# A change to a kernel

A Trainium2 kernel in Tile. Each change is traced through the code before it is run; then its result is given, and at the end why.

## The inputs

From the reference program:

~~~python
D_MODEL = 1024
BATCH = 1
SEQ = 512
DEPTH = 1
GRID_W = 64
CTX_LEN = 256
GLA_HEADS = 4
GLA_DK = 64
GLA_DV = 128
GLA_KEY = GLA_HEADS * GLA_DK
GLA_VAL = GLA_HEADS * GLA_DV
GLA_RANK = 16
GLA_CHUNK = 64
GATE_NORMALIZER = 16.0
POOL_WINDOWS = (2, 4, 8, 16)
POOL_GROUPS = 4
POOL_CH = 128
POOL_WIDTH = POOL_GROUPS * POOL_CH
N_BRANCHES = 2
N_EXPERTS = 16
D_EXPERT = 1024
EC_CAPACITY = 2
EPS = 1e-6
CTX_COLS = (GLA_KEY, GLA_VAL, GLA_RANK, GLA_RANK)
N_CTX_COLS = GLA_KEY + GLA_VAL + 2 * GLA_RANK
ALL_COLS = (N_CTX_COLS, GLA_KEY, GLA_VAL, POOL_WIDTH, N_BRANCHES * D_MODEL)
D_IN = N_CTX_COLS + GLA_KEY + GLA_VAL + POOL_WIDTH + N_BRANCHES * D_MODEL
DEPTH_2 = 2
HEAD_DIM = 64
ROPE_THETA = 10000.0
NORM_EPS = 1e-6
QUERY_BLOCK = 128
N_MEM = 256
SWA_HEADS = 8
SWA_KV_HEADS = 2
SWA_WINDOW = 128
NSA_HEADS = 8
NSA_KV_GROUPS = 2
NSA_CMP_BLOCK = 32
NSA_CMP_STRIDE = 16
NSA_SEL_BLOCK = 64
NSA_N_SEL = 16
NSA_WINDOW = 512
NSA_FORCE_BONUS = 1e4
MLA_HEADS = 8
N_BRANCH = 3
def setup_inputs(seed=0):
    out = dict(first_inputs(seed))
    for name, value in second_inputs(seed + 1).items():
        if name != "x":
            out[name + "_2"] = value
    return out
def setup_inputs(seed=0):
    import zlib
    import numpy as np
    out = dict(_drawn_inputs(seed))
    spreads = {}
    factors = {'ctx': 2.72,
     'c_ctx': 3.761,
     'norm1_g': 6.382,
     'norm2_g': 7.023,
     'b_decay': 6.935,
     'gla_norm_g': 8.0,
     'swa_sinks_2': 5.187,
     'nsa_pe_k_2': 8.0,
     'nsa_pe_v_2': 2.712,
     'mla_q_norm_2': 4.65,
     'mla_kv_norm_2': 2.802,
     'norm_xattn_2': 3.425}
    for name, (base, spread) in spreads.items():
        noise = np.random.default_rng([zlib.crc32(name.encode()), seed]).standard_normal(out[name].shape)
        drawn = base * np.exp(spread * noise) if base else spread * noise
        out[name] = jnp.asarray(drawn.astype(out[name].dtype))
    for name, factor in factors.items():
        out[name] = (out[name] * factor).astype(out[name].dtype)
    return out
~~~

## The kernel

This version passes the check below. Parts that the changes do not touch are left out, as marked.

~~~python
import concourse.bass as bass
import concourse.tile as tile
from concourse import mybir
F32 = mybir.dt.float32
F32R = mybir.dt.float32r
I32 = mybir.dt.int32
U8 = mybir.dt.uint8
AF = mybir.ActivationFunctionType
ALU = mybir.AluOpType
AX = mybir.AxisListType.X
P = 128
T = 512
NT = 4
CT = 256
D = 1024
ND = 8
EPS = 1e-6
NEG = -1e30
class Kern:
# ... lines 20 to 22 left out
    def bank(self, tag, bufs):
        return self.psum.tile([P, 512], F32, tag=tag, name=tag, bufs=bufs)
    def hi_lo(self, src, hi, lo, scale=None):
        nc = self.nc
        if scale is None:
            nc.scalar.copy(hi, src)
            nc.vector.tensor_tensor(lo, src, hi.bitcast(F32), op=ALU.subtract)
        else:
            nc.scalar.activation(hi, src, AF.Copy, scale=scale)
            nc.vector.scalar_tensor_tensor(lo, src, scale, hi.bitcast(F32), op0=ALU.mult, op1=ALU.subtract)
    def wraw(self, src, r0, nk, c0, C):
        raw = self.wp.tile([P, self.WR], F32, tag="wr", name="wr", bufs=self.WRB)
        raw = raw[:, :nk * C].rearrange("p (k c) -> p k c", c=C)
        self.nc.sync.dma_start(raw, src[r0:r0 + nk * P, c0:c0 + C].rearrange("(k p) c -> p k c", p=P))
        return raw
    def wtiles(self, nk, C):
        hi = self.wp.tile([P, self.WR], F32R, tag="wh", name="wh", bufs=self.WHB)
        lo = self.wp.tile([P, self.WR], F32R, tag="wl", name="wl", bufs=self.WHB)
        return tuple(t[:, :nk * C].rearrange("p (k c) -> p k c", c=C) for t in (hi, lo))
    def wload(self, src, r0, nk, c0, C):
        raw = self.wraw(src, r0, nk, c0, C)
        hi, lo = self.wtiles(nk, C)
        self.hi_lo(raw, hi, lo)
        return hi, lo
    def mm3(self, ps, w, x, ks, start=True, stop=True):
        nc = self.nc
        n = len(ks)
        for i, (kw, kx) in enumerate(ks):
# ... lines 51 to 53 left out
    def proj_T(self, ps, w, c, M, x, n0, N, nk, start=True, stop=True, k0=0):
        self.mm3(
            ps,
            tuple((lambda k, t=t: t[:, k, c:c + M]) for t in w),
            tuple((lambda k, t=t: t[:, k, n0:n0 + N]) for t in x),
            [(k, k0 + k) for k in range(nk)], start, stop,
        )
    def proj_tok(self, ps, w, c, C, x, n0, nk, start=True, stop=True, k0=0):
# ... lines 62 to 67 left out
            nc.tensor.matmul(ps, xl, wh, start=False, stop=stop and k == nk - 1)
    def sq_acc(self, acc, src, first, N):
        nc = self.nc
        if first:
            nc.scalar.activation(acc, src, AF.Square)
            return
        sq = self.sp.tile([P, 512], F32, tag="tm", name="sq", bufs=5)
        nc.scalar.activation(sq[:, :N], src, AF.Square)
# ... lines 76 to 90 stand in the diff
        for t in range(nt):
            tm = self.cp.tile([P, D], F32, tag="tm", name="tm", bufs=4)
            nc.scalar.dma_start(tm, src[t * P:(t + 1) * P, :])
            if t == 0:
                tms = []
            tms.append(tm)
        for k in range(ND):
            ps = self.bank("t", 2)
            for t in range(nt):
                nc.tensor.transpose(ps[:, t * P:(t + 1) * P], tms[t][:, k * P:(k + 1) * P], self.ident)
            (nc.scalar.copy if k % 2 else nc.vector.tensor_copy)(dst[:, k], ps[:, :ntok])
    def columns(self, name, parts):
        nc = self.nc
        n = sum(v.shape[0] // P for v in parts)
        rows = self.tmp("rows")[:, :P]
        cols = self.cst.tile([P, n], F32, name=name)
        r, offs = 0, []
        for v in parts:
            m = v.shape[0] // P
            nc.gpsimd.dma_start(rows[r:r + m, :], v.rearrange("(k p) -> k p", p=P))
            offs.append(r)
            r += m
        ps = self.bank(self.pst, 2)
        nc.tensor.transpose(ps[:, :n], rows[:n, :], self.ident[:n, :n])
        nc.vector.tensor_copy(cols, ps[:, :n])
        return cols, offs
    def run(self):
        tc, nc, a = self.tc, self.nc, self.a
        with tc.tile_pool(name="cst", bufs=1) as self.cst:
            cst = self.cst
            self.pst = "t"
            self.xT = cst.tile([P, ND, T], F32, name="xT")
            self.ident = self.const("k_ident")
            self.ones = cst.tile([P, P], F32, name="ones")
            nc.vector.memset(self.ones, 1.0)
            self.block1()
            self.block2()
    def const(self, name, dt=F32, pool=None):
        src = self.a[name]
        t = (pool or self.cst).tile(list(src.shape), dt, name=name)
        self.nc.gpsimd.dma_start(t, src)
        return t
    def block1(self):
        tc, nc, a = self.tc, self.nc, self.a
        self.WR, self.WRB, self.WHB = 1024, 3, 2
        with tc.tile_pool(name="wp1", bufs=1) as self.wp, tc.tile_pool(name="b1", bufs=1) as self.sp, tc.tile_pool(name="dr1", bufs=1, space=bass.MemoryType.DRAM) as self.dram:
            with tc.tile_pool(name="psA", bufs=1, space=bass.MemoryType.PSUM) as self.psum:
# ... lines 138 to 143 left out
        with tc.tile_pool(name="wpm", bufs=1) as self.wp, tc.tile_pool(name="moe", bufs=1) as self.sp:
            self.moe()
    def ada_first(self):
        nc, a, sp = self.nc, self.a, self.sp
        cc = sp.tile([P, 2, ND], F32, name="cc")
        th = sp.tile([P, 2, ND], F32, name="cth")
        for i, n in enumerate(("c", "c_ctx")):
            nc.scalar.activation(th[:, i], self.c1[n], AF.Tanh, scale=0.5)
# ... lines 152 to 156 left out
        for n in range(4):
            ps = self.bank("mm", 3)
            for q in range(4):
                if q % 2:
                    raw = self.wraw(w, q * 256, 2, n * 512, 512)
                else:
                    raw = self.cp.tile([P, 2, 512], F32, tag="aw", name="aw", bufs=3)
                    nc.sync.dma_start(raw, w[q * 256:q * 256 + 256, n * 512:n * 512 + 512].rearrange("(k p) c -> p k c", p=P))
                for i in range(2):
                    k = 2 * q + i
                    nc.tensor.matmul(ps[:2, :], cc[:, :, k], raw[:, i, :], start=k == 0, stop=k == ND - 1)
            nc.vector.tensor_copy(row[:, n * 512:(n + 1) * 512], ps[:2, :])
        ps = self.bank("t", 2)
        for m in range(16):
            nc.tensor.transpose(ps[:, 2 * m:2 * m + 2], row[:, m * P:(m + 1) * P], self.ident[:2, :2])
        ada = self.cst.tile([P, 2, 16], F32, name="ada01")
        b = self.c1["ada_b"][:, 0:16]
        for i in range(2):
            nc.vector.tensor_tensor(ada[:, i], ps[:, 0:32].rearrange("p (m i) -> p i m", i=2)[:, i], b, op=ALU.add)
        for i in range(2):
# ... lines 177 to 191 stand in the diff
                    nc.vector.tensor_scalar(acc, raw[:, i, :], self.cc[:, 0, k:k + 1], None, op0=ALU.mult)
                else:
                    nc.vector.scalar_tensor_tensor(acc, raw[:, i, :], self.cc[:, 0, k:k + 1], acc, op0=ALU.mult, op1=ALU.add)
        ps = self.bank("t", 2)
        for m in range(4):
            nc.tensor.matmul(ps[:, m:m + 1], acc[:, m * P:(m + 1) * P], self.ones[:, 0:1], start=True, stop=True)
        c = slice(4 * n, 4 * n + 4)
        nc.vector.tensor_tensor(self.ada[:, c], ps[:, 0:4], self.c1["ada_b"][:, 16 + 4 * n:20 + 4 * n], op=ALU.add)
        if n == 1:
            self.gt1 = self.ada[:, 0:8]
        if n == 7:
            ada = self.ada
            self.gt1, self.sh2, self.a2, self.gt2 = (ada[:, 8 * i:8 * i + 8] for i in range(4))
            nc.vector.scalar_tensor_tensor(self.a2, self.a2, 1.0, self.c1["norm2_g"], op0=ALU.add, op1=ALU.mult)
    def modulated(self, x, N, a, sh, hi, lo):
        nc, sp = self.nc, self.sp
        acc = sp.tile([P, 512], F32, tag="acc", name="acc", bufs=1)[:, :N]
        for k in range(ND):
            self.sq_acc(acc, x[:, k], k == 0, N)
        r = sp.tile([P, 512], F32, tag="rstd", name="rstd", bufs=1)[:, :N]
        self.rstd(acc, D, N, r)
        for k in range(ND):
            u = sp.tile([P, 512], F32, tag="tm", name="u", bufs=5)[:, :N]
            nc.vector.scalar_tensor_tensor(u, x[:, k], a[:, k:k + 1], r, op0=ALU.mult, op1=ALU.mult)
            nc.scalar.activation(hi[:, k], u, AF.Identity, bias=sh[:, k:k + 1])
            nc.vector.scalar_tensor_tensor(lo[:, k], u, sh[:, k:k + 1], hi[:, k].bitcast(F32), op0=ALU.add, op1=ALU.subtract)
    def mixer1(self):
        tc, nc, a, sp = self.tc, self.nc, self.a, self.sp
        hx = tuple(sp.tile([P, ND, T], F32R, name=f"hx{i}") for i in range(2))
# ... lines 221 to 226 stand in the diff
            kd = [gp.tile([P, T + CT], F32, name=f"kd{h}") for h in range(4)]
            rT = gp.tile([33, T + CT], F32, name="rT")
            nc.vector.memset(rT[32:33, :], 1.0)
            with tc.tile_pool(name="b1c", bufs=1, side="right") as cp:
                self.cp = cp
                x = cp.tile([P, ND, T], F32, name="x")
                cT = cp.tile([P, ND, CT], F32, name="cT")
                hc = tuple(cp.tile([P, ND, CT], F32R, name=f"hc{i}") for i in range(2))
# ... lines 235 to 237 left out
                self.modulated(x, T, ada[:, 0, 8:16], ada[:, 0, 0:8], *hx)
# ... lines 239 to 241 left out
                self.probe("h1", hx[0][:, 0].bitcast(F32))
                both = ((hx, 0, T), (hc, T, CT))
                w = self.wload(W, 0, ND, 768, 32)
                for x, o, N in both:
                    ps = self.bank("mm", 3)
                    self.proj_T(ps[:32, :N], w, 0, 32, x, 0, N, ND)
                    nc.vector.tensor_copy(rT[0:32, o:o + N], ps[:32, :N])
                for b in range(2):
                    w = self.wload(W, 0, ND, b * P, P)
                    for x, o, N in both:
                        ps = self.bank("mm", 3)
                        self.proj_T(ps[:, :N], w, 0, P, x, 0, N, ND)
                        for s in range(2):
                            src = ps[s * 64:s * 64 + 64, :N]
                            nc.scalar.copy(kd[2 * b + s][0:64, o:o + N], src)
                            nc.vector.tensor_copy(kd[2 * b + s][64:128, o:o + N], src)
                for c in range(2):
                    w = [self.wload(W, q * 512, 4, 256 + c * 256, 256) for q in range(2)]
                    for t in range(6):
                        x, n0 = (hx, t * P) if t < 4 else (hc, (t - 4) * P)
                        ps = self.bank("mm", 3)
                        for q in range(2):
                            self.proj_tok(ps[:, :256], w[q], 0, 256, x, n0, 4, start=q == 0, stop=q == 1, k0=4 * q)
                        (nc.scalar.copy if t % 2 else nc.vector.tensor_copy)(vt[:, t, c * 256:c * 256 + 256], ps[:, :256])
            with tc.tile_pool(name="gla", bufs=1) as gp:
                self.gla(gp, hx, kd, vt, rT, og)
                for c in range(ND):
                    for j in range(2):
                        w = self.wload(W, 0, ND, 2080 + j * D + c * P, P)
                        ps = self.bank("mm", 3)
                        self.proj_T(ps, w, 0, P, hx, 0, T, ND)
# ... lines 273 to 314 stand in the diff
        W = a["w_in"][0]
        NC, NX = T // 64, CT // 64
        upb = gp.tile([33, 512], F32, name="upb")
        nc.vector.memset(upb[0:32, :], 0.0)
        for d in range(2):
            nc.gpsimd.dma_start(upb[16 * d:16 * d + 16, 256 * d:256 * d + 256], a["w_decay_up"][0, d])
            nc.gpsimd.dma_start(upb[32:33, 256 * d:256 * d + 256], a["b_decay"][0, d:d + 1])
# ... lines 322 to 324 left out
        for d in range(2):
            nc.vector.tensor_copy(smask[:, d].rearrange("p (t c) -> p t c", c=P), sm[:, d].unsqueeze(1).to_broadcast([P, NT, P]))
        la = gp.tile([P, 6, 512], F32, name="la")
        for t in range(6):
            ps = self.bank("mm", 3)
            nc.tensor.matmul(ps, rT[:, t * P:(t + 1) * P], upb, start=True, stop=True)
            e = gp.tile([P, 512], F32, tag="E", name="e", bufs=2)
            nc.scalar.activation(e, ps, AF.Abs)
            nc.scalar.activation(e, e, AF.Exp, scale=-1.0)
            nc.scalar.activation(e, e, AF.Ln, bias=1.0)
# ... lines 335 to 338 left out
        for h in range(4):
            b, s = divmod(h, 2)
            if s == 0:
                w = self.wload(W, 0, ND, 800 + b * P, P)
                psq = self.bank("mm", 3)
                self.proj_T(psq, w, 0, P, hx, 0, T, ND)
                qs = []
                for s2 in range(2):
                    qd = gp.tile([P, T], F32, tag="qd", name="qd", bufs=2)
                    src = psq[s2 * 64:s2 * 64 + 64, :]
                    nc.scalar.activation(qd[0:64, :], src, AF.Copy, scale=0.125)
                    nc.vector.tensor_scalar(qd[64:128, :], src, 0.125, None, op0=ALU.mult)
                    qs.append(qd)
            qd = qs[s]
            hc = slice(h * P, h * P + P)
# ... lines 354 to 356 left out
            for o, n in ((0, NT), (T, 2)):
                N = n * P
# ... lines 359 to 365 left out
                B, E, M = big("B", 2)[:, :N], big("E", 2)[:, :N], big("M", 2)[:, :N]
                nc.scalar.copy(B, ps[:, :N])
                nc.scalar.activation(E, ps[:, :N], AF.Exp)
                B3, E3, M3 = (x.rearrange("p (n c) -> p n c", c=64) for x in (B, E, M))
                c0 = o // 64
                for d, last in ((0, 63), (1, 0)):
                    r = slice(64 * d, 64 * d + 64)
                    nc.vector.tensor_copy(dec[r, c0:c0 + 2 * n], E3[r, :, last])
                if o == 0:
                    nc.vector.tensor_tensor(q1, qd, E, op=ALU.mult)
                    for d, mid in ((0, 31), (1, 32)):
                        r = slice(64 * d, 64 * d + 64)
                        nc.vector.tensor_tensor(M3[r], B3[r], B3[r, :, mid:mid + 1].to_broadcast([64, 2 * n, 64]), op=ALU.subtract)
                    E = big("E", 2)[:, :N]
                    nc.scalar.activation(E, M, AF.Exp)
                    nc.vector.tensor_tensor(q2, qd, E, op=ALU.mult)
                    E = big("E", 2)[:, :N]
                    nc.scalar.activation(E, M, AF.Exp, scale=-1.0)
                    nc.vector.tensor_tensor(k3, kd[h][:, 0:T], E, op=ALU.mult)
                    M = big("M", 2)[:, :N]
                    M3 = M.rearrange("p (n c) -> p n c", c=64)
                for d, last in ((0, 63), (1, 0)):
                    r = slice(64 * d, 64 * d + 64)
                    nc.vector.tensor_tensor(M3[r], B3[r, :, last:last + 1].to_broadcast([64, 2 * n, 64]), B3[r], op=ALU.subtract)
                E = big("E", 2)[:, :N]
# ... lines 391 to 393 left out
            for g, n in ((0, 4), (4, 2)):
                ps = self.bank("t", 2)
                for i in range(n):
                    nc.tensor.transpose(ps[:, i * P:(i + 1) * P], k4[:, (g + i) * P:(g + i + 1) * P], self.ident)
                (nc.scalar.copy if g else nc.vector.tensor_copy)(
# ... lines 399 to 401 left out
            for t0, n in ((0, 4), (4, 2)):
                for s in range(2):
                    r = slice(64 * s, 64 * s + 64)
# ... lines 405 to 407 left out
                    (nc.scalar.copy if s else nc.vector.tensor_copy)(
                        kv4[:, t0:t0 + n, s], ps[:, :n * P].rearrange("p (n c) -> p n c", c=P))
            S = self.xT[:, 6:8].rearrange("p a (b c) -> p (a b) c", c=P)
            Sc = gp.tile([P, P], F32, tag="Sc", name="Sc", bufs=1)
            def step(dst, src, n, r):
                nc.vector.scalar_tensor_tensor(dst[r], src[r], dec[r, n:n + 1], kv[r, n], op0=ALU.mult, op1=ALU.add)
            seq = []
            for d in range(2):
                r = slice(64 * d, 64 * d + 64)
# ... lines 417 to 419 left out
                one, src = [], kv[:, cn[0]]
                for n in cn[1:-1]:
                    one.append((Sc, src, n, r))
                    src = Sc
                one.append((S[:, xn[0]], src, cn[-1], r))
                for n, m in zip(xn[:-1], xn[1:]):
                    one.append((S[:, m], S[:, n], n, r))
                seq.append(one)
# ... lines 428 to 430 left out
            A = None
            for d in range(2):
                ps = self.bank("s", 2)
                r = slice(64 * d, 64 * d + 64)
                for t in range(NT):
                    tt = slice(t * P, (t + 1) * P)
                    nc.tensor.matmul(ps[:, tt], k3[r, tt], q2[r, tt], start=True, stop=True)
                sc = big("A", 2)
                nc.gpsimd.memset(sc, 0.0)
                nc.vector.copy_predicated(sc, smask[:, d], ps)
                if d:
                    nc.vector.tensor_tensor(A, A, sc, op=ALU.add)
                else:
                    A = sc
            w = self.wload(W, 0, ND, 1056 + h * P, P)
            psg = self.bank("mm", 3)
            self.proj_T(psg, w, 0, P, hx, 0, T, ND)
            th, sg = big("th"), big("sg", 4)
            nc.scalar.activation(th, psg, AF.Tanh, scale=0.5)
            nc.vector.scalar_tensor_tensor(sg, th, 1.0, psg, op0=ALU.add, op1=ALU.mult)
            ps = self.bank("pv", 1)
            for t in range(NT):
                tt = slice(t * P, (t + 1) * P)
# ... lines 454 to 457 left out
            o = big("o")
            nc.vector.tensor_copy(o, ps)
            self.probe(f"o{h}", o)
            acc = sp.tile([P, 512], F32, tag="tm", name="oacc", bufs=5)
            nc.scalar.activation(acc, o, AF.Square)
            r = sp.tile([P, 512], F32, tag="rstd", name="rstd", bufs=1)
            self.rstd(acc, P, T, r)
# ... lines 465 to 476 stand in the diff
                    rows[:, g, t].unsqueeze(2).to_broadcast([P, 8, 64]),
# ... lines 478 to 492 stand in the diff
                for i in range(2):
                    nc.tensor.matmul(ps, ut[i][:, t * P:(t + 1) * P], box[:, t], start=t + i == 0, stop=t == NT - 1 and i == 1)
            m = pp.tile([P, T], F32, tag="pmn", name="pmn", bufs=1)
# ... lines 496 to 502 stand in the diff
            self.mm3(ps, tuple((lambda k, t=t: t[:, 0, :]) for t in wg), ((lambda k: mh[0]), (lambda k: mh[1])), [(0, 0)])
            self.hi_lo(ps, pm[0][:, g], pm[1][:, g], scale=self.c1["pool_scale"][:, g:g + 1])
    def moe(self):
        tc, nc, a, sp = self.tc, self.nc, self.a, self.sp
        E, CAP = 16, 64
        cst = self.cst
        xT = self.xT
        hh = [sp.tile([P, NT, D], F32R, name=f"hh{i}") for i in range(2)]
# ... lines 511 to 516 stand in the diff
            wr = mp.tile([P, ND, E], F32, name="wrt")
# ... lines 518 to 542 stand in the diff
            nc.scalar.activation(aff, aff, AF.Exp)
            nc.vector.reduce_sum(st[:, 1], aff, axis=AX)
            nc.vector.reciprocal(st[:, 1], st[:, 1])
            nc.vector.tensor_tensor(aff, aff, st[:, 1].unsqueeze(2).to_broadcast([P, NT, E]), op=ALU.mult)
            self.probe("aff", aff)
            ps = self.bank("t", 2)
            for t in range(NT):
                nc.tensor.transpose(ps[:E, t * P:(t + 1) * P], aff[:, t, :], self.ident)
            aT = mp.tile([E, T], F32, name="aT")
            nc.vector.tensor_copy(aT, ps[:E, :])
            for i in range(CAP // 8):
                m8 = mp.tile([E, 8], F32, tag="m8", name="m8", bufs=2)
                nc.vector.max(out=m8, in_=aT)
                nc.vector.match_replace(out=aT, in_to_replace=m8, in_values=aT, imm_value=-1.0)
            nc.vector.tensor_scalar(aT, aT, 0.0, None, op0=ALU.is_lt)
            ps = self.bank("t", 2)
            for t in range(NT):
                nc.tensor.transpose(ps[:, t * E:(t + 1) * E], aT[:, t * P:(t + 1) * P], self.ident[:E, :E])
# ... lines 561 to 613 stand in the diff
                    ps = self.bank(tag, 2)
                    for q in range(4):
                        whole_words = q == 3
                        w = self.wraw(src, q * 256, 2, h * 512, 512)
                        if not whole_words:
                            w2 = self.wtiles(2, 512)
                            self.hi_lo(w, *w2)
                        for k in range(2):
                            last = q == 3 and k == 1
                            if whole_words:
                                nc.tensor.matmul(ps, x(2 * q + k).bitcast(F32), w[:, k, :], start=False, stop=last)
                                continue
                            for i in range(2):
                                nc.tensor.matmul(ps, x(2 * q + k), w2[i][:, k, :], start=q + k + i == 0, stop=last and i == 1)
                    pss.append(ps)
                return pss
            def whole(ps, tag):
                b = mp.tile([CAP, 512], F32, tag="half", name="half", bufs=2)
                nc.scalar.copy(b, ps[64:128, :])
                s = mp.tile([CAP, 512], F32, tag=tag, name=tag, bufs=2 if tag == "gs" else 1)
                nc.vector.tensor_tensor(s, ps[0:64, :], b, op=ALU.add)
                return s
            aTs, ys = {}, {}
            def up(e):
                gps = product(a["w_gate_e"][0, e], lambda k: xg[e][:, k, :], "g")
                ups = product(a["w_up_e"][0, e], lambda k: xg[e][:, k, :], "u")
                psT = self.bank("x", 1)
                for h in range(2):
                    g = whole(gps[h], "gs")
                    u = whole(ups[h], "us")
                    th = mp.tile([CAP, 512], F32, tag="th", name="th", bufs=1)
                    nc.scalar.activation(th, g, AF.Tanh, scale=0.5)
                    nc.vector.scalar_tensor_tensor(g, th, 1.0, g, op0=ALU.add, op1=ALU.mult)
                    nc.vector.tensor_tensor(g, g, u, op=ALU.mult)
                    for i in range(4):
                        f = 4 * h + i
                        nc.tensor.transpose(psT[:, f * CAP:(f + 1) * CAP], g[:, i * P:(i + 1) * P], self.ident[:CAP, :CAP])
                t = mp.tile([P, ND, P], F32R, tag="aT", name="aT", bufs=2)
                self.hi_lo(psT.rearrange("p (k s) -> p k s", s=CAP), t[:, :, 0:CAP], t[:, :, CAP:P], scale=0.5)
                aTs[e] = t
            def down(e):
# ... lines 655 to 657 left out
                if s == 0:
                    ys[p] = tuple(mp.tile([P, D], F32R, tag=f"y{i}", name=f"y{i}", bufs=2) for i in range(2))
                r = slice(64 * s, 64 * s + 64)
                for h in range(2):
                    y = whole(yps[h], "gs")
                    c = slice(h * 512, h * 512 + 512)
                    nc.vector.tensor_scalar(y, y, wgt[:, e:e + 1], None, op0=ALU.mult)
                    nc.scalar.copy(ys[p][0][r, c], y)
                    nc.vector.tensor_tensor(ys[p][1][r, c], y, ys[p][0][r, c].bitcast(F32), op=ALU.subtract)
            def scatter(ps_):
                for k in range(ND):
                    ps = self.bank("sc", 1)
                    n = 0
                    for p in ps_:
                        for i in range(2):
                            nc.tensor.matmul(ps, ys[p][i][:, k * P:(k + 1) * P], ohT[:, p, :], start=n == 0, stop=n == 2 * len(ps_) - 1)
                            n += 1
                    nc.vector.scalar_tensor_tensor(xT[:, k], ps, self.gt2[:, k:k + 1], xT[:, k], op0=ALU.mult, op1=ALU.add)
            gather(0)
            for e in range(E + 1):
                if e < E:
# ... lines 679 to 684 stand in the diff
                        scatter([e // 2 - 2, e // 2 - 1])
        self.probe("x2T", xT)
    def unit(self, name, dt=F32R):
        return self.sp.tile([P, 512], dt, tag="un", name=name, bufs=self.NU)
    def tmp(self, name, dt=F32):
        return self.sp.tile([P, 512], dt, tag="tm", name=name, bufs=5)
    def block2(self):
        tc, nc, a = self.tc, self.nc, self.a
        self.WR, self.WRB, self.WHB, self.NU = 1024, 3, 2, 45
        self.pst = "pt"
        with (
            tc.tile_pool(name="cst2", bufs=1) as self.cst,
            tc.tile_pool(name="wp2", bufs=1) as self.wp,
            tc.tile_pool(name="b2", bufs=1) as self.sp,
            tc.tile_pool(name="dr2", bufs=1, space=bass.MemoryType.DRAM) as self.dram,
            tc.tile_pool(name="psD", bufs=1, space=bass.MemoryType.PSUM) as self.psum,
        ):
            self.constants2()
            self.memory()
            xs = [self.xT[:, k] for k in range(ND)]
            r = self.norm_units(xs, None, D)
            for k in range(ND):
                nc.vector.scalar_tensor_tensor(xs[k], xs[k], self.c1["final_norm_g"][:, k:k + 1], r, op0=ALU.mult, op1=ALU.mult)
            self.probe("xb", self.xT)
            for l in range(2):
                self.layer(l)
            self.finish(self.xT, self.cf)
    def constants2(self):
        nc, a, cst = self.nc, self.a, self.cst
# ... lines 714 to 716 left out
        self.g2 = [{n: cols[:, off[l * 6 + i]:] for i, n in enumerate(names)} for l in range(2)]
# ... lines 718 to 721 left out
        self.sink = cst.tile([P, 16], F32, name="sink")
        nc.gpsimd.dma_start(self.sink, a["swa_sinks_2"].rearrange("l h -> (l h)").unsqueeze(0).to_broadcast([P, 16]))
        self.nsink = cst.tile([P, 16], F32, name="nsink")
        nc.vector.tensor_scalar(self.nsink, self.sink, -1.0, None, op0=ALU.mult)
        def rounded(name):
            r = cst.tile([P, 256], F32R, name=name + "r")
            t = self.tmp(name)[:, :256]
# ... lines 729 to 731 left out
        self.identr = cst.tile([P, P], F32R, name="identr")
        nc.vector.tensor_copy(self.identr, self.ident)
        self.mask = rounded("k_mask")
        rot = rounded("k_rot").rearrange("p (n c) -> p n c", c=P)
        self.rot32f = cst.tile([32, 32], F32, name="rot32f")
# ... lines 737 to 739 left out
        pi = self.unit("pos", I32)
        nc.gpsimd.dma_start(pi, a["positions_2"][0:1, :].to_broadcast([P, T]))
# ... lines 742 to 747 left out
        for i in range(2):
# ... lines 749 to 751 left out
            for q, add in ((1, 0.25), (0, 0.0)):
                k = self.tmp("k")
                r = self.tmp("r")
# ... lines 755 to 769 left out
    def norm_units(self, xs, g, n, N=512):
        nc = self.nc
        acc = self.sp.tile([P, 512], F32, tag="acc", name="acc", bufs=1)[:, :N]
# ... lines 773 to 779 left out
        r = self.sp.tile([P, 512], F32, tag="rstd", name="rstd", bufs=1)[:, :N]
# ... lines 781 to 810 left out
    def mmT(self, ps, w, c, M, x, ks, start=True, stop=True, w0=0):
# ... lines 812 to 818 left out
    def block128(self, src, c0, x, nk=ND, tag="mm"):
        w = self.wload(src, 0, nk, c0, P)
        ps = self.bank(tag, 2)
        self.mmT(ps, w, 0, P, x, range(nk))
        return ps
    def rope(self, ps, i, rows=P):
# ... lines 825 to 832 left out
        nc.vector.tensor_tensor(t1, ps, cos, op=ALU.mult)
# ... lines 834 to 852 left out
    def v_stack(self, ps, nt=NT):
# ... lines 854 to 859 left out
        p3 = pt.rearrange("p (t g d) -> p t g d", g=2, d=64)
# ... lines 861 to 867 left out
        return self.sp.tile([P, n], F32, tag=name, name=name, bufs=4)
    def ptile(self, name="p"):
        return self.sp.tile([P, 512], F32, tag="p", name=name, bufs=4)
# ... lines 871 to 880 left out
    def causal(self, passes, v, O, gate=None, start=True, stop=True):
# ... lines 882 to 884 left out
        for u in range(2):
            for t in (2 * u, 2 * u + 1):
                N = (t + 1) * P
# ... lines 888 to 899 left out
            for t in (2 * u, 2 * u + 1):
                N = (t + 1) * P
# ... lines 902 to 916 left out
    def windowed(self, q, k, v, O, h):
# ... lines 918 to 932 left out
        for t in range(NT):
            N = P if t == 0 else 256
# ... lines 935 to 937 left out
        nc.scalar.activation(es, nm, AF.Exp, bias=self.sink[:, h:h + 1])
        nc.vector.tensor_tensor(den, den, es, op=ALU.add)
        nc.vector.reciprocal(rin, den)
        for t in range(NT):
            N = P if t == 0 else 256
# ... lines 943 to 975 left out
    def layer(self, l):
        nc, a, xT, g = self.nc, self.a, self.xT, self.g2[l]
        W = a["w_in_2"][l]
# ... lines 979 to 1025 left out
        def nsa(hd, O):
            gr, hh = divmod(hd, 4)
# ... lines 1028 to 1082 left out
    def branch(self, l, b, gate, o):
        nc, xT = self.nc, self.xT
        W = self.a[("w_br_a_2", "w_br_b_2", "w_br_c_2")[b]][l]
# ... lines 1086 to 1101 left out
    def misc(self, W, h):
        nc = self.nc
        raw = self.wp.tile([P, self.WR], F32, tag="wr", name="wr", bufs=self.WRB)[:, :512].rearrange("p (k c) -> p k c", c=64)
# ... lines 1105 to 1107 left out
        w = self.wp.tile([P, self.WR], F32R, tag="wh", name="wh", bufs=self.WHB).rearrange("p (k c) -> p k c", c=P)
        self.hi_lo(raw, w[:, :, 0:64], w[:, :, 64:128])
        ps = self.bank("mm", 2)
# ... lines 1111 to 1125 left out
        cos, sin, _ = self.rope_t[1]
# ... lines 1127 to 1134 left out
    def compress(self, l, W, h):
# ... lines 1136 to 1142 left out
        for i in range(2):
            ps = self.block128(W, 1280 + i * P, h)
            x = self.sp.tile([P, 528], F32, tag="cx", name="cx", bufs=1)
            for g in range(2):
                src = ps[64 * g:64 * g + 64, :].rearrange("p (m j) -> p j m", j=2)
# ... lines 1148 to 1187 left out
        nc.vector.tensor_tensor(e3, e3, m.unsqueeze(2).to_broadcast([P, 16, 32]), op=ALU.subtract)
# ... lines 1189 to 1194 left out
        nc.vector.tensor_tensor(e3, e3, d.unsqueeze(2).to_broadcast([P, 16, 32]), op=ALU.mult)
        return e
    def mla_heads(self, l, h0, ql, kl, kp, out):
        nc, a = self.nc, self.a
        sc = 96 ** -0.5
        tiles = {h: [self.unit("mq") for _ in range(4)] for h in range(h0, h0 + 4)}
# ... lines 1201 to 1205 left out
        ps = self.bank("mm", 2)
# ... lines 1207 to 1214 left out
        for pp in range(2):
# ... lines 1216 to 1220 left out
        raw = self.wraw(a["mla_w_kv_b_2"][l], 0, 2, h0 * P, 512)
# ... lines 1222 to 1225 left out
        for pp in range(2):
# ... lines 1227 to 1232 left out
        for t in range(NT):
# ... lines 1234 to 1239 left out
            p3 = ps[:, :256].rearrange("p (h d) -> p h d", d=64)
# ... lines 1241 to 1244 left out
    def mem_kv(self, l):
        nc, a, g = self.nc, self.a, self.g2[l]["norm_mem_2"]
        W = a["w_xkv_2"][l]
# ... lines 1248 to 1276 left out
    def cross(self, l, kv):
        nc, a, xT = self.nc, self.a, self.xT
        sc = 128 ** -0.5
# ... lines 1280 to 1322 left out
    def ffn(self, l):
        nc, a, xT = self.nc, self.a, self.xT
        F = 2816
        h = self.norm_units([xT[:, k] for k in range(ND)], self.g2[l]["norm_ffn_2"], D)
        W, Wd = a["w_gate_up_2"][l], a["w_down_2"][l]
# ... lines 1328 to 1348 left out
    def finish(self, x, g):
        nc, sp = self.nc, self.sp
        acc = sp.tile([P, 512], F32, tag="acc", name="acc", bufs=1)
        for k in range(ND):
            self.sq_acc(acc, x[:, k], k == 0, T)
        r = sp.tile([P, 512], F32, tag="rstd", name="rstd", bufs=1)
# ... lines 1355 to 1369 left out
    same = (i[:, None] // 64) == (i[None, :] // 64)
# ... lines 1371 to 1431 left out
~~~

## The check

Each version is built for the chip and then run in the instruction-level simulator with its race detector on. The run must end, and the outputs must be finite and agree with the reference within bounds. A version can fail by a data race, a semaphore race, a deadlock, NaN or inf, wrong values, a read of memory that it has not written, or a refusal by the build. The simulator fills memory that was never written with NaN and refuses most reads of bytes that still belong to an earlier tile. Tile gives a tile its slot at its first write; tiles of one tag take their slots in the order in which the code first writes them, while other ready work may be reordered; a deadlock over slots is found when the kernel is built.

## Change 1, to the kernel above

~~~diff
--- before.py
+++ after.py
@@ -76,15 +76,22 @@
         nc.vector.tensor_tensor(acc, acc, sq[:, :N], op=ALU.add)
     def rstd(self, acc, n, N, dst):
         nc = self.nc
+        nt = N // P
         ps = self.bank(self.pst, 2)
-        nc.tensor.matmul(ps[:, :N], self.ones, acc, start=True, stop=True)
-        v, y, w = (self.tmp("rt")[:, :N] for _ in range(3))
-        nc.vector.tensor_scalar(v, ps[:, :N], 1.0 / n, EPS, op0=ALU.mult, op1=ALU.add)
-        nc.scalar.activation(y, v, AF.Ln)
-        nc.scalar.activation(y, y, AF.Exp, scale=-0.5)
-        nc.vector.tensor_tensor(w, y, y, op=ALU.mult)
-        nc.vector.scalar_tensor_tensor(w, w, -0.5, v, op0=ALU.mult, op1=ALU.mult)
-        nc.vector.scalar_tensor_tensor(dst, w, 1.5, y, op0=ALU.add, op1=ALU.mult)
+        for t in range(nt):
+            nc.tensor.matmul(ps[:, t:t + 1], acc[:, t * P:(t + 1) * P], self.ones[:, 0:1], start=True, stop=True)
+        v, y, w = (self.sp.tile([P, 4], F32, tag="rs", name="rs", bufs=6)[:, :nt] for _ in range(3))
+        nc.vector.tensor_scalar(v, ps[:, :nt], 1.0 / n, EPS, op0=ALU.mult, op1=ALU.add)
+        nc.vector.tensor_scalar(y.bitcast(I32), v.bitcast(I32), 1, None, op0=ALU.logical_shift_right)
+        nc.vector.tensor_scalar(y.bitcast(I32), y.bitcast(I32), -1.0, 1597463007.0, op0=ALU.mult, op1=ALU.add)
+        for _ in range(3):
+            nc.vector.tensor_tensor(w, y, y, op=ALU.mult)
+            nc.vector.scalar_tensor_tensor(w, w, -0.5, v, op0=ALU.mult, op1=ALU.mult)
+            nc.vector.scalar_tensor_tensor(y, w, 1.5, y, op0=ALU.add, op1=ALU.mult)
+        ps = self.bank(self.pst, 2)
+        for t in range(nt):
+            nc.tensor.matmul(ps[:, t * P:(t + 1) * P], y[:, t:t + 1].to_broadcast([P, P]), self.ident, start=True, stop=True)
+        nc.scalar.copy(dst, ps[:, :N])
     def load_T(self, src, ntok, dst):
         nc = self.nc
         nt = ntok // P
@@ -177,15 +184,14 @@
             s = ada[:, i, 8:16]
             nc.vector.scalar_tensor_tensor(s, s, 1.0, self.c1["norm1_g"], op0=ALU.add, op1=ALU.mult)
         return ada
-    def ada_part(self, n, sp):
+    def ada_part(self, n):
         nc = self.nc
         w = self.a["ada_w"][0]
         if n == 0:
             self.ada = self.cst.tile([P, 32], F32, name="ada25")
-        acc = sp.tile([P, 512], F32, tag="adaacc", name="adaacc", bufs=1)
+        acc = self.tmp("adaacc")
         for q in range(4):
-            raw = sp.tile([P, 2, 512], F32, tag="aw", name="aw", bufs=3)
-            nc.sync.dma_start(raw, w[q * 256:q * 256 + 256, 2048 + n * 512:2560 + n * 512].rearrange("(k p) c -> p k c", p=P))
+            raw = self.wraw(w, q * 256, 2, 2048 + n * 512, 512)
             for i in range(2):
                 k = 2 * q + i
                 if k == 0:
@@ -221,6 +227,7 @@
         og = tuple(sp.tile([P, 4, T], F32R, name=f"og{i}") for i in range(2))
         W = a["w_in"][0]
         self.xd = self.dram.tile([ND, P, T], F32, name="xd")
+        self.ud = self.dram.tile([4, P, T], F32, name="ud")
         self.gd = [self.dram.tile([ND, P, T], F32, name=f"gd{j}") for j in range(2)]
         vt = self.xT[:, 0:6]
         with tc.tile_pool(name="gla0", bufs=1) as gp:
@@ -273,42 +280,56 @@
                         g = self.gate_tile()
                         nc.scalar.activation(g, ps, AF.Tanh, scale=0.5)
                         nc.sync.dma_start(self.gd[j][c], g)
+                    if c < 6:
+                        self.ada_part(c)
+                    if c % 2:
+                        w = self.wload(W, 0, ND, 1568 + (c // 2) * P, P)
+                        ps = self.bank("mm", 3)
+                        self.proj_T(ps, w, 0, P, hx, 0, T, ND)
+                        u = self.gate_tile()
+                        nc.scalar.copy(u, ps)
+                        nc.sync.dma_start(self.ud[c // 2], u)
                 self.probe("free_gla", None)
         with tc.tile_pool(name="pm", bufs=1) as mo:
             pm = tuple(mo.tile([P, 4, T], F32R, name=f"pm{i}") for i in range(2))
-            with tc.tile_pool(name="plp", bufs=1, side="right") as pp:
-                self.pool_branch(pp, hx, pm)
             with tc.tile_pool(name="mo", bufs=1) as mo:
+                with tc.tile_pool(name="plp", bufs=1, side="right") as pp:
+                    self.pool_branch(pp, pm)
                 self.mixer1_out(mo, hx, og, pm)
     def gate_tile(self):
         return self.sp.tile([P, T], F32, tag="gate", name="gate", bufs=3)
     def mixer1_out(self, sp, hx, og, pm):
         nc, a = self.nc, self.a
-        y = tuple(sp.tile([P, ND, T], F32R, name=f"y{i}") for i in range(2))
-        for c in range(ND):
-            if c % 2 == 0:
-                self.ada_part(c // 2, sp)
-            ys = []
-            for j, (ww, src) in enumerate((("w_gla_proj", og), ("w_pool_proj", pm))):
+        r2 = self.cst.tile([P, T], F32, name="r2")
+        y0 = sp.tile([P, ND, T], F32, name="ya")
+        y = hx
+        for j, (ww, src) in enumerate((("w_gla_proj", og), ("w_pool_proj", pm))):
+            for c in range(ND):
+                if j == 0 and c in (2, 5):
+                    self.ada_part(6 + c // 5)
                 g = self.gate_tile()
                 nc.sync.dma_start(g, self.gd[j][c])
                 w = self.wload(a[ww][0], 0, 4, c * P, P)
                 ps = self.bank("mm", 3)
                 self.proj_T(ps, w, 0, P, src, 0, T, 4)
-                yt = sp.tile([P, T], F32, tag="yt", name="yt", bufs=3)
-                nc.vector.scalar_tensor_tensor(yt, g, 1.0, ps, op0=ALU.add, op1=ALU.mult)
-                ys.append(yt)
-            nc.vector.tensor_tensor(ys[0], ys[0], ys[1], op=ALU.add)
-            self.hi_lo(ys[0], y[0][:, c], y[1][:, c], scale=0.5)
+                if j == 0:
+                    nc.vector.scalar_tensor_tensor(y0[:, c], g, 1.0, ps, op0=ALU.add, op1=ALU.mult)
+                    continue
+                t = self.tmp("yt")
+                nc.vector.scalar_tensor_tensor(t, g, 1.0, ps, op0=ALU.add, op1=ALU.mult)
+                nc.gpsimd.tensor_tensor(t, t, y0[:, c], op=ALU.add)
+                self.hi_lo(t, y[0][:, c], y[1][:, c], scale=0.5)
+        acc = self.sp.tile([P, 512], F32, tag="acc", name="acc", bufs=1)
         for j in range(ND):
-            if j % 2 == 0:
-                self.ada_part(4 + j // 2, sp)
             w = self.wload(a["w_out"][0], 0, ND, j * P, P)
             ps = self.bank("mm", 3)
             self.proj_T(ps, w, 0, P, y, 0, T, ND)
             t = self.tmp("xo")
             nc.sync.dma_start(t, self.xd[j])
             nc.vector.scalar_tensor_tensor(self.xT[:, j], ps, self.gt1[:, j:j + 1], t, op0=ALU.mult, op1=ALU.add)
+            self.sq_acc(acc, self.xT[:, j], j == 0, T)
+        self.rstd(acc, D, T, r2)
+        self.r2 = r2
         self.probe("x1T", self.xT)
     def gla(self, gp, hx, kd, vt, rT, og):
         nc, a, sp = self.nc, self.a, self.sp
@@ -465,12 +486,11 @@
             nc.vector.scalar_tensor_tensor(o, o, self.c1["gla_norm_g"][:, 0:1], r, op0=ALU.mult, op1=ALU.mult)
             nc.vector.tensor_tensor(o, o, sg, op=ALU.mult)
             self.hi_lo(o, og[0][:, h], og[1][:, h], scale=0.5)
-    def pool_branch(self, pp, hx, pm):
+    def pool_branch(self, pp, pm):
         nc, a = self.nc, self.a
-        W = a["w_in"][0]
         rows, cols = self.const("k_prow", pool=pp), self.const("k_pcol", pool=pp)
         for g in range(4):
-            box = pp.tile([P, NT, T], F32R, tag="box", name="box", bufs=1)
+            box = pp.tile([P, NT, T], F32R, tag="box", name="box", bufs=2)
             for t in range(NT):
                 nc.gpsimd.tensor_tensor(
                     box[:, t].rearrange("p (r c) -> p r c", c=64),
@@ -478,15 +498,12 @@
                     cols[:, g].unsqueeze(1).to_broadcast([P, 8, 64]), op=ALU.mult)
             icnt = pp.tile([P, T], F32, tag="icnt", name="icnt", bufs=2)
             nc.gpsimd.dma_start(icnt, a["k_icnt"][g:g + 1, :].to_broadcast([P, T]))
-            w = self.wload(W, 0, ND, 1568 + g * P, P)
-            ps = self.bank("mm", 3)
-            self.proj_T(ps, w, 0, P, hx, 0, T, ND)
             u = pp.tile([P, T], F32, tag="u0", name="u0", bufs=2)
-            nc.scalar.copy(u, ps)
+            nc.sync.dma_start(u, self.ud[g])
             pt = self.bank("t", 2)
             for t in range(NT):
                 nc.tensor.transpose(pt[:, t * P:(t + 1) * P], u[:, t * P:(t + 1) * P], self.ident)
-            ut = [pp.tile([P, T], F32R, tag=f"ut{i}", name="ut", bufs=1) for i in range(2)]
+            ut = [pp.tile([P, T], F32R, tag=f"ut{i}", name="ut", bufs=2) for i in range(2)]
             self.hi_lo(pt, *ut)
             ps = self.bank("s", 2)
             for t in range(NT):
@@ -496,7 +513,7 @@
             nc.vector.tensor_tensor(m, ps, icnt, op=ALU.mult)
             nc.vector.tensor_tensor(m, m, u, op=ALU.subtract)
             self.probe(f"pool{g}", m)
-            mh = [pp.tile([P, T], F32R, tag=f"mh{i}", name="mh", bufs=1) for i in range(2)]
+            mh = [pp.tile([P, T], F32R, tag=f"mh{i}", name="mh", bufs=2) for i in range(2)]
             self.hi_lo(m, *mh)
             wg = self.wload(a["pool_w"][0, g], 0, 1, 0, P)
             ps = self.bank("mm", 3)
@@ -511,6 +528,7 @@
         oh = sp.tile([P, NT, E * CAP], F32R, name="oh")
         ohT = sp.tile([P, E // 2, T], F32R, name="ohT")
         wgt = sp.tile([CAP, E], F32, name="wgt")
+        aff = sp.tile([P, NT, E], F32, name="aff")
         with tc.tile_pool(name="moe0", bufs=1) as mp, tc.tile_pool(name="psB", bufs=1, space=bass.MemoryType.PSUM) as self.psum:
             self.sp = sp = mp
             h2 = mp.tile([P, ND, T], F32, name="h2")
@@ -518,25 +536,28 @@
             nc.gpsimd.dma_start(wr, a["w_router"][0].rearrange("(k p) e -> p k e", p=P))
             iota = self.const("k_iota", pool=mp)
             sut = self.const("k_sut", pool=mp)
-            acc = sp.tile([P, 512], F32, tag="acc", name="acc", bufs=1)
+            wr2 = mp.tile([P, ND, E], F32, name="wr2")
+            nc.vector.tensor_tensor(wr2, wr, self.a2.unsqueeze(2).to_broadcast([P, ND, E]), op=ALU.mult)
+            psr = self.bank("mm", 2)
             for k in range(ND):
-                self.sq_acc(acc, xT[:, k], k == 0, T)
-            r = sp.tile([P, 512], F32, tag="rstd", name="rstd", bufs=1)
-            self.rstd(acc, D, T, r)
-            psr = self.bank("mm", 3)
+                nc.tensor.matmul(psr[:E, :], wr2[:, k, :], xT[:, k], start=k == 0, stop=k == ND - 1)
+            psc = self.bank("mm", 2)
             for k in range(ND):
-                u = sp.tile([P, 512], F32, tag="tm", name="u", bufs=5)
-                nc.vector.scalar_tensor_tensor(u, xT[:, k], self.a2[:, k:k + 1], r, op0=ALU.mult, op1=ALU.mult)
+                nc.tensor.matmul(psc[:E, 0:1], wr[:, k, :], self.sh2[:, k:k + 1], start=k == 0, stop=k == ND - 1)
+            lgc = mp.tile([E, 1], F32, name="lgc")
+            nc.vector.tensor_copy(lgc, psc[:E, 0:1])
+            lg = mp.tile([E, T], F32, name="lg")
+            nc.vector.tensor_tensor(lg, psr[:E, :], self.r2[:E, :], op=ALU.mult)
+            nc.vector.tensor_scalar(lg, lg, lgc, None, op0=ALU.add)
+            for k in range(ND):
+                u = self.tmp("u")
+                nc.vector.scalar_tensor_tensor(u, xT[:, k], self.a2[:, k:k + 1], self.r2, op0=ALU.mult, op1=ALU.mult)
                 nc.scalar.activation(h2[:, k], u, AF.Identity, bias=self.sh2[:, k:k + 1])
-                nc.tensor.matmul(psr[:E, :], wr[:, k, :], h2[:, k], start=k == 0, stop=k == ND - 1)
             self.probe("h2T", h2)
-            lg = mp.tile([E, T], F32, name="lg")
-            nc.vector.tensor_copy(lg, psr[:E, :])
             ps = self.bank("t", 2)
             for t in range(NT):
                 nc.tensor.transpose(ps[:, t * E:(t + 1) * E], lg[:, t * P:(t + 1) * P], self.ident[:E, :E])
             s3 = ps[:, :NT * E].rearrange("p (t e) -> p t e", e=E)
-            aff = mp.tile([P, NT, E], F32, name="aff")
             st = mp.tile([P, 2, NT], F32, name="affst")
             nc.vector.reduce_max(st[:, 0], s3, axis=AX)
             nc.vector.tensor_tensor(aff, s3, st[:, 0].unsqueeze(2).to_broadcast([P, NT, E]), op=ALU.subtract)
@@ -561,53 +582,63 @@
             mk = mp.tile([P, NT, E], F32, name="mk")
             nc.vector.tensor_copy(mk, ps[:, :NT * E].rearrange("p (t e) -> p t e", e=E))
             ps = self.bank("t", 2)
-            for t in range(NT):
-                c = slice(t * E, (t + 1) * E)
-                for u in range(t):
-                    nc.tensor.matmul(ps[:, c], self.ones, mk[:, u, :], start=u == 0, stop=False)
-                nc.tensor.matmul(ps[:, c], sut, mk[:, t, :], start=t == 0, stop=True)
+            mf = mk.rearrange("p t e -> p (t e)")
+            nc.tensor.matmul(ps[:, 0:64], sut, mf, start=True, stop=True)
+            nc.tensor.matmul(ps[:, 64:128], self.ones, mf, start=True, stop=True)
+            tot = mp.tile([P, NT, E], F32, name="tot")
+            nc.vector.tensor_copy(tot, ps[:, 64:128].rearrange("p (t e) -> p t e", e=E))
             slot = mp.tile([P, NT, E], F32, name="slot")
-            nc.vector.scalar_tensor_tensor(slot, ps[:, :NT * E].rearrange("p (t e) -> p t e", e=E), 1.0, mk, op0=ALU.add, op1=ALU.mult)
-            for t in range(NT):
-                nc.vector.tensor_tensor(
-                    oh[:, t].rearrange("p (e s) -> p e s", s=CAP),
-                    iota.unsqueeze(1).to_broadcast([P, E, CAP]),
-                    slot[:, t].unsqueeze(2).to_broadcast([P, E, CAP]), op=ALU.is_equal)
+            nc.vector.tensor_scalar(slot, ps[:, 0:64].rearrange("p (t e) -> p t e", e=E), 1.0, None, op0=ALU.add)
+            for t in range(1, NT):
+                nc.vector.tensor_tensor(slot[:, t:NT], slot[:, t:NT], tot[:, t - 1:t].to_broadcast([P, NT - t, E]), op=ALU.add)
+            nc.vector.tensor_tensor(slot, slot, mk, op=ALU.mult)
+            for g in range(4):
+                for t in range(NT):
+                    nc.vector.tensor_tensor(
+                        oh[:, t, g * 256:(g + 1) * 256].rearrange("p (e s) -> p e s", s=CAP),
+                        iota.unsqueeze(1).to_broadcast([P, 4, CAP]),
+                        slot[:, t, 4 * g:4 * g + 4].unsqueeze(2).to_broadcast([P, 4, CAP]), op=ALU.is_equal)
             self.probe("oh", oh.bitcast(F32))
-            for t in range(NT):
-                for q in range(2):
+            for q in range(2):
+                for t in range(NT):
                     ps = self.bank("s", 2)
                     for i in range(4):
                         k = 4 * q + i
                         nc.tensor.transpose(ps[:, i * P:(i + 1) * P], h2[:, k, t * P:(t + 1) * P], self.ident)
                     c = slice(q * 512, q * 512 + 512)
                     self.hi_lo(ps, hh[0][:, t, c], hh[1][:, t, c])
-            for p in range(E // 2):
-                ps = self.bank("s", 2)
-                for t in range(NT):
-                    nc.tensor.transpose(ps[:, t * P:(t + 1) * P], oh[:, t, p * P:(p + 1) * P].bitcast(F32), self.ident)
-                (nc.scalar.copy if p % 2 else nc.vector.tensor_copy)(ohT[:, p], ps)
-            ps = self.bank("t", 2)
-            for e in range(E):
-                for t in range(NT):
-                    nc.tensor.matmul(ps[:CAP, e:e + 1], oh[:, t, e * CAP:(e + 1) * CAP].bitcast(F32), aff[:, t, e:e + 1],
-                                     start=t == 0, stop=t == NT - 1)
-            nc.vector.tensor_copy(wgt, ps[:CAP, :E])
         with tc.tile_pool(name="moe1", bufs=1) as mp, tc.tile_pool(name="psC", bufs=1, space=bass.MemoryType.PSUM) as self.psum:
             xg = {}
             def gather(g):
-                t4 = [mp.tile([P, ND, P], F32R, tag="xg", name="xg", bufs=6) for _ in range(4)]
+                t4 = [mp.tile([P, 2, ND, P], F32R, tag="xg", name="xg", bufs=3) for _ in range(2)]
                 for k in range(ND):
+                    ps = self.bank("x", 1)
                     for i in range(2):
-                        ps = self.bank("x", 1)
                         for t in range(NT):
-                            nc.tensor.matmul(ps[:, :256], hh[i][:, t, k * P:(k + 1) * P], oh[:, t, g * 256:(g + 1) * 256],
+                            nc.tensor.matmul(ps[:, i * 256:(i + 1) * 256], hh[i][:, t, k * P:(k + 1) * P], oh[:, t, g * 256:(g + 1) * 256],
                                              start=t == 0, stop=t == NT - 1)
-                        for j in range(4):
+                    for i in range(2):
+                        for j in range(2):
                             (nc.scalar.copy if i else nc.vector.tensor_copy)(
-                                t4[j][:, k, i * CAP:(i + 1) * CAP], ps[:, j * CAP:(j + 1) * CAP])
+                                t4[j][:, :, k, i * CAP:(i + 1) * CAP],
+                                ps[:, i * 256 + j * P:i * 256 + (j + 1) * P].rearrange("p (e s) -> p e s", s=CAP))
                 for j in range(4):
-                    xg[4 * g + j] = t4[j]
+                    xg[4 * g + j] = t4[j // 2][:, j % 2]
+            def slots():
+                for p in range(E // 2):
+                    ps = self.bank("sc", 1)
+                    for t in range(NT):
+                        nc.tensor.transpose(ps[:, t * P:(t + 1) * P], oh[:, t, p * P:(p + 1) * P].bitcast(F32), self.ident)
+                    (nc.scalar.copy if p % 2 else nc.vector.tensor_copy)(ohT[:, p], ps)
+                ps = self.bank("sc", 1)
+                for p in range(E // 2):
+                    for t in range(NT):
+                        nc.tensor.matmul(ps[:, 2 * p:2 * p + 2], oh[:, t, p * P:(p + 1) * P].bitcast(F32), aff[:, t, 2 * p:2 * p + 2],
+                                         start=t == 0, stop=t == NT - 1)
+                p3 = ps[:, 0:E].rearrange("p (q s) -> p q s", s=2)
+                w3 = wgt.rearrange("p (q s) -> p q s", s=2)
+                for s in range(2):
+                    nc.vector.tensor_copy(w3[:, :, s], p3[64 * s:64 * s + 64, :, s])
             def product(src, x, tag):
                 pss = []
                 for h in range(2):
@@ -679,6 +710,8 @@
                     if e % 4 == 2 and e + 2 < E:
                         gather(e // 4 + 1)
                     up(e)
+                    if e == 0:
+                        slots()
                 if e:
                     down(e - 1)
                     if e % 4 == 0:
~~~

### Trace

1. Hunks in order.
   - `rstd`: column sums in `ps[:, t:t+1]`, new tag "rs" ([P,4], bufs 6), integer-seeded Newton, a second bank for the broadcast, a ScalarE copy to `dst`.
   - `ada_part`: accumulator from tag "tm", weights through "wr".
   - `mixer1`: DRAM tile `ud`; `ada_part(0..5)` and the pool projection move into the gate loop; "plp" opens inside "mo".
   - `mixer1_out`: `r2` in cst, `y0` in mo, `y = hx`, j loop outermost, squares accumulated, `rstd` into `r2`.
   - `pool_branch`: `u` loaded from `ud`; box, ut, mh get two buffers.
   - `moe`: `aff` moves to the outer pool; router from `wr2`, `psr`, `psc`, `r2`; prefix counts from two matmuls; one-hots by group.
   - `gather`: xg tiles [P,2,ND,P], bufs 3; one bank holds both halves. `slots()` runs in moe1 on bank "sc".

2. `rstd`, first half. With N=512, nt=4; with N=256, nt=2. `matmul(ps[:, t:t+1], acc[:, t*P:(t+1)*P], self.ones[:, 0:1])` gives out[m] = sum over k of acc[k, t*128+m], so token m of block t sits on partition m. Does the `start=True` of t=1 destroy column 0? The Trainium skill's PSUM page says `first_mm` clears bits over the bank, not data. Each column is a one-matmul group, so column 0 stays readable.

3. `rstd`, the seed. The shift acts on raw int32 bits of v. Next comes `-1.0` times and `+ 1597463007.0`, which VectorE does in fp32 on converted integers. Is the rounding harmful? Values near 1.6e9 round to 128, and near 5e8 to 32 or 64; against a 2^23 mantissa this is about 1e-5 relative. The usual seed error is at most about 3.4 percent; Newton takes it to about 1.7e-3, then 5e-6, then fp32 rounding. The update `w = -0.5*y*y*v`, `y = (w+1.5)*y` is right. v is at least EPS, so it is positive.

4. `rstd`, second half. `y[:, t:t+1].to_broadcast([P, P])` is the stationary operand: out[m,n] = sum over k of y[k]·ident[k,n] = y[n], the same on every partition. Four 128-column groups fill 0..511 of one bank, and `nc.scalar.copy(dst, ps[:, :N])` reads only written columns. Stationary step 0 is an element step along the free dimension, with dim 0 still stepping one row. Can the two banks of one call block each other? The first one's only reader is the `tensor_scalar` before Newton, so it is released before the second is written.

5. `ada_part`. `wraw(w, q*256, 2, ..., 512)` needs 2·512 = 1024 columns, equal to WR. The accumulator takes one of five "tm" slots; `rstd` no longer takes three. Are all n visited once? In the gate loop c=0..5 gives 0..5. In `mixer1_out`, c=2 gives 6+0=6 and c=5 gives 6+1=7. `ada` is created at n=0, `gt1` is fixed at n=1 and rebound at n=7, before the w_out loop reads it. No index is missing.

6. `ud`. c=1,3,5,7 write `ud[0..3]` with columns 1568 + (c//2)·128, which are the columns the removed lines used for g=0..3. The source `u` is a "gate" tile, three buffers, written by ScalarE, then read by the DMA. Each is transient. `pool_branch` reads `ud[g]` after all four were traced; it is a pool tile in DRAM, so its write and read are tracked. All four rows have a writer.

7. `mixer1_out`. Does `y = hx` overwrite hx while it is needed? hx is last read by the gate and pool projections, all traced earlier; `pool_branch` no longer takes hx. In the j=0 pass `y0[:, c]` is written for all eight c; in j=1 it is read per c by gpsimd, SBUF only, which is legal. Then `hi_lo(t, y[0][:, c], y[1][:, c], scale=0.5)`. The sum and the 0.5 equal the removed form. c=0 and c=7 both find y0 written.

8. Space in that phase: plp now holds box 16 KiB, icnt 4, u0 4, ut 8, pmn 2, mh 8, rows and cols about 1.5; with y0 16 and pm 16. Add hx 32, og 16, wp1 28, xT 16, gate 6, tm 10, acc and rstd 4, and small constants: near 190 KiB, against about 208. cst gains 2 KiB for `r2`; the totals of the gla phase and block 2 cannot be formed, since lines are left out.

9. `r2`. `sq_acc(acc, self.xT[:, j], j == 0, T)` initialises on j=0 and adds for j=1..7, then `rstd(acc, D, T, r2)` runs with tag "t" of psA still open, alongside mm 3, t 2, s 2 and pv 1: eight banks. r2 lives in cst, so it survives into `moe`.

10. Router. Logit = sum of wr·(x·a2·r + sh2) = r·sum(wr·a2·x) + sum(wr·sh2). `psr` is the first sum, `psc` the second, `lg = psr*r2 + lgc`. r2 is equal on all partitions, so `self.r2[:E, :]` is legitimate. `psr` and `psc` hold both "mm" banks with nothing else asking in psB (mm 2, t 2, s 2). The reassociation moves logits at fp32 rounding only.

11. Slots. For t=1: slot[1:4] += tot[0]; t=2: slot[2:4] += tot[1]; t=3: slot[3] += tot[2]. Block 3 gets tot 0+1+2, as the removed loop did; then +1 and times mk match. The ones group's start clears only bits; the finished sut data in columns 0..63 stay. One-hots: g=3 writes columns 768..1023, so all 1024 are covered for each t.

12. `gather`. For k, i=0 fills columns 0..255 over four matmuls and closes, then i=1 opens 256..511: the groups are sequential, not interleaved, so the cleared bits cost nothing. j=1, i=1 reads 384..511, experts 2 and 3 of the group, into `t4[1][:, :, k, 64:128]`. `xg[4g+3] = t4[1][:, 1]`: correct. Do three buffers deadlock? At e=2, tiles (0,1) and (2,3) occupy two; the new pair needs the third and the slot of (0,1), whose last reader is up(1), already traced. At e=6 and e=10 it repeats. The cycle does not form.

13. `slots()`. It runs after up(0); down(0) at e=1 is the first reader of wgt, and scatter of ohT comes later still. Matmul gives [128,2] per pair; rows 0..63 column 0 and rows 64..127 column 1 are the wanted ones. `p3[64*s:64*s+64, :, s]` into `w3[:, :, s]` gives wgt[:, 2q+s]. oh and `aff` sit in the moe pool, so they outlive moe0. The 64-to-0 partition move has one input and starts on a quadrant boundary. "sc" has one buffer and every use is copied out before the next.

14. Weighed: no printed line shows a fault. The riskiest new access is `slots()` reading `aff` and `oh` after moe0 closes, closed by `aff = sp.tile(...)` standing before `self.sp = sp = mp`. Remaining doubt lies in builder acceptance of the step-0 stationary operand and int32 arithmetic, and in the 2 KiB of `r2` in phases whose sum is not visible. The forecast is a pass.

Verdict before the run: it passes the check (chance of passing: 80 in 100).

### Result

The version passed the check.

## Why change 1 passed

A near version deadlocked:

~~~text
DeadlockException: Deadlock detected!
Tile y0_2976 (needed by I-3225, InstActivation from kernel.py::31) is waiting for a slot of tag 'y0' (without tag= or offset=, a tile's tag is its name) of pool 'mo' (bufs=1); all of that tag's slots are held by y0_2975.
Tile yt_3352 (needed by I-3353, InstTensorScalarPtr from kernel.py::319) is waiting for a slot of tag 'tm' of pool 'b1' (bufs=5); all of that tag's slots are held by yt_3222, yt_3248, yt_3274, yt_3300, yt_3326.
[cut]
~~~

From that version to this one:

~~~diff
--- before.py
+++ after.py
@@ -302,6 +302,6 @@
         nc, a = self.nc, self.a
         r2 = self.cst.tile([P, T], F32, name="r2")
-        y0 = sp.tile([P, ND, T], F32, name="y0")
-        y = tuple(sp.tile([P, ND, T], F32R, name=f"y{i}") for i in range(2))
+        y0 = sp.tile([P, ND, T], F32, name="ya")
+        y = hx
         for j, (ww, src) in enumerate((("w_gla_proj", og), ("w_pool_proj", pm))):
             for c in range(ND):
~~~

The near version broke on the naming of `mixer1_out`'s tiles. `y0_2976` and `y0_2975` share tag `y0` of pool `mo`, one slot, because a tile's tag is by default its name; the message states this rule. In the near version the first pass's tile `y0` (the accumulator below) was named "y0", and the tuple `y` also named its first tile `f"y{i}"`, so "y0".

The accumulator got the slot first. The first write of the listed `y0`, the activation I-3225 in `hi_lo(t, y[0][:, c], ...)` at j=1, c=0, waited for it. The accumulator is still read for c=1 to 7, and each `yt` tile is freed only by its own `hi_lo`, which writes into the waiting tile. Five `yt` tiles filled tag 'tm' (bufs=5) behind the stalled step, so the sixth, `yt_3352` at c=5, waited too, before the accumulator's last reads.

Here `name="ya"` gives the accumulator its own tag, and `y = hx` allocates no second pair. `hx` has the shape and dtype needed, and its last projections, the gates and pool inputs, stand earlier: the pool projection moved into the gate loop, and `pool_branch(pp, pm)` no longer takes `hx`.

On a chip. No chip run of this version is shown, and a pass in the simulator leaves that open.

The trace in hindsight. The forecast was right. Step 7 checked one of the two lines that differ: it asked whether `y = hx` overwrites data still needed and closed that with the earlier gate and pool projections. The trace never compared tile names or tags in pool `mo`, so the collision that `name="ya"` and `y = hx` avoid stayed unexamined. The pass settles the doubts left open in step 14, for the build and simulator only: the step-0 stationary operand, the int32 seed arithmetic, and the 2 KiB of `r2`. Step 8 left the totals of the gla phase and block 2 unformed because lines are left out.

To carry over. When a change adds a tile to a pool, compare its name or tag with every other tile of that pool, names built by f-string included: with bufs=1, an equal tag (by default the name) makes the later tile wait for the earlier one's last use.
